# A change to a kernel

A Trainium2 kernel in Tile. Each change is traced through the code before it is run; then its result is given, and at the end why.

## The inputs

From the reference program:

~~~python
D_MODEL = 1024
BATCH = 1
SEQ = 1024
DEPTH = 1
N_Q_HEADS = 8
N_KV_HEADS = 2
HEAD_DIM = 64
WINDOW = 128
ATTN_BLOCK = WINDOW
ROPE_THETA = 10000.0
MLSTM_HEADS = 4
MLSTM_HEAD_DIM = 128
MLSTM_CHUNK = 64
CONV_WIDTH = 4
D_FF = -(-8 * D_MODEL // (3 * 256)) * 256
NORM_EPS = 1e-6
ATTN_Q_WIDTH = N_Q_HEADS * HEAD_DIM
ATTN_KV_WIDTH = N_KV_HEADS * HEAD_DIM
MLSTM_WIDTH = MLSTM_HEADS * MLSTM_HEAD_DIM
IN_SPLIT_SIZES = (ATTN_Q_WIDTH, ATTN_KV_WIDTH, ATTN_KV_WIDTH,
                  MLSTM_WIDTH, MLSTM_WIDTH, MLSTM_WIDTH, MLSTM_WIDTH,
                  MLSTM_HEADS, MLSTM_HEADS, D_MODEL, D_MODEL)
IN_WIDTH = sum(IN_SPLIT_SIZES)
RET_HEADS = 8
DSA_HEADS = 8
RET_WIDTH = RET_HEADS * HEAD_DIM
DSA_WIDTH = DSA_HEADS * HEAD_DIM
MIX_WIDTH = RET_WIDTH + DSA_WIDTH
IDX_HEADS = 8
IDX_DIM = 64
TOPK_MAX = 256
RET_CHUNK = 128
Q_BLOCK = 128
D_FF_2 = 2816
CONV_WIDTH_2 = 3
EPS = 1e-6
_drawn_inputs = setup_inputs
def setup_inputs(seed=0):
    out = dict(first_inputs(seed))
    for name, value in second_inputs(seed + 1).items():
        if name != "x":
            out[name + "_2"] = value
    return out
def setup_inputs(seed=0):
    import zlib
    import numpy as np
    out = dict(_drawn_inputs(seed))
    spreads = {}
    factors = {'conv_b': 8.0,
     'attn_sinks': 7.722,
     'mix_norm_post_2': 4.027,
     'ffn_norm_pre_2': 3.753,
     'ffn_norm_post_2': 5.511,
     'conv_b_2': 7.57}
    for name, (base, spread) in spreads.items():
        noise = np.random.default_rng([zlib.crc32(name.encode()), seed]).standard_normal(out[name].shape)
        drawn = base * np.exp(spread * noise) if base else spread * noise
        out[name] = __import__('jax').numpy.asarray(drawn.astype(out[name].dtype))
    for name, factor in factors.items():
        out[name] = (out[name] * factor).astype(out[name].dtype)
    return out
~~~

## The kernel

This version passes the check below. Parts that the changes do not touch are left out, as marked.

~~~python
import itertools
import math
from contextlib import ExitStack
import numpy as np
import concourse.bass as bass
from concourse import mybir
F32 = mybir.dt.float32
F32R = mybir.dt.float32r
BF16 = mybir.dt.bfloat16
I32 = mybir.dt.int32
AF = mybir.ActivationFunctionType
ALU = mybir.AluOpType
AX = mybir.AxisListType
P = 128
S = 1024
D = 1024
NT = S // P
KT = D // P
NF = 22
EPS = 1e-6
HALF = 512
# ... lines 22 to 29 left out
KAPPA = 0.25 / math.sqrt(128.0)
# ... lines 31 to 37 left out
_rest = 2 * math.pi
for _i in range(5):
    _p = math.floor(_rest * 2.0 ** (5 + 8 * _i)) / 2.0 ** (5 + 8 * _i) if _i < 4 else float(np.float32(_rest))
    TWO_PI.append(_p)
# ... lines 42 to 47 left out
class Steps:
    def __init__(self):
        self.now, self.due, self.quota = 0, {}, 0.0
    def at(self, lag, fn, early=False):
        self.due.setdefault((self.now + lag, early), []).append(fn)
    def run(self, early=False):
        for fn in self.due.pop((self.now, early), []):
            fn()
class Builder:
    def __init__(self, tc, I, out, dbg=None):
        self.tc, self.nc, self.I, self.out, self.dbg = tc, tc.nc, I, out, dbg or {}
    def pool(self, es, name, bufs=1, space=None):
        kw = dict(name=name, bufs=bufs, reuse_waits="tile")
        if space is not None:
            kw["space"] = space
        return es.enter_context(self.tc.tile_pool(**kw))
    def setup(self, es):
        nc = self.nc
        self.big = self.pool(es, "big", 3)
        self.wp = self.pool(es, "wp")
        self.cp = self.pool(es, "cp")
        self.rows = self.pool(es, "rows", 3)
        self.psp = es.enter_context(self.tc.tile_pool(name="psp", bufs=8, space=bass.MemoryType.PSUM))
        self.dram = es.enter_context(self.tc.tile_pool(name="dram", bufs=1, space=bass.MemoryType.DRAM))
        self.ident = self.cp.tile([P, P], F32, name="ident")
# ... lines 73 to 79 stand in the diff
        nc.sync.dma_start(self.ccol, self.I["c"])
        self.mhalf = self.cp.tile([P, 8], F32, name="mhalf")
        nc.vector.memset(self.mhalf, -0.5)
        self.zeros = self.cp.tile([P, 8], F32, name="zeros")
        nc.vector.memset(self.zeros, 0.0)
    def ps(self):
        return self.psp.tile([P, 512], F32, tag="pa", bufs=3, name="pa")
    def pd(self):
        return self.psp.tile([P, 512], F32, tag="pd", bufs=4, name="pd")
    def bigtile(self, shape, dt):
        return self.big.tile(shape, dt, tag="big", name="big")
    def mm3(self, ps, lh, ll, rh, rl, start, stop):
        mm = self.nc.tensor.matmul
        mm(ps, lh, rh, start=start, stop=False)
        mm(ps, lh, rl, start=False, stop=False)
        mm(ps, ll, rh, start=False, stop=stop)
    def row(self, src):
        t = self.rows.tile([P, D], F32, tag="row", name="row")
        self.nc.sync.dma_start(t, src.partition_broadcast(P))
        return t
    def rstd(self, pool, ssum, n, width, eps=EPS):
        nc = self.nc
        v = pool.tile([P, width], F32, tag="rs_v", bufs=8, name="rs_v")
        nc.vector.tensor_scalar(v, ssum, 1.0 / n, eps, op0=ALU.mult, op1=ALU.add)
# ... lines 104 to 127 stand in the diff
        W = {("o", i): w for i, w in enumerate(w0)}
        src = lambda kind, i: self.I["wu"][UNITS[names.get(kind, kind)] + i]
        grow, arow, shift = rows
# ... lines 131 to 136 stand in the diff
                slot()
                steps.run()
                steps.now += 1
        def load(tb, x):
            xin = pool.tile([P, D], F32, tag="xin", bufs=2, name="xin")
            nc.sync.dma_start(xin, x[tb * P : (tb + 1) * P, :])
            return xin
        def square(x, ss):
            junk = pool.tile([P, D], BF16, tag="junk", bufs=1, name="junk")
# ... lines 146 to 167 stand in the diff
            c = slice(u * 256, (u + 1) * 256)
            nc.vector.tensor_mul(mix[:, tb, c], ps[:, :256], grow[:, c])
# ... lines 170 to 184 stand in the diff
        for tb, ps in held.items():
            part(0, tb, ps)
        first = [tb for tb in (5, 6, 7, 0, 1, 2, 3, 4) if tb not in held] if held else list(range(NT))
# ... lines 188 to 194 stand in the diff
        hidden, acc = {}, []
        rows2 = rows2()
        def gate_up(f):
            w = W["gu", f]
            prev, pss, cs = [None, None], {}, {}
            def convolve(h, j, ps):
                col = j * NF + f
                wc = [self.cols[:, C_CONV2W + i * 2 * NF + col : C_CONV2W + i * 2 * NF + col + 1] for i in range(3)]
                bc = self.cols[:, C_CONV2B + col : C_CONV2B + col + 1]
                raw = pool.tile([P, 2 + HALF], F32, tag=f"raw{j}", bufs=2, name="craw")
                if h == 0:
                    nc.gpsimd.memset(raw[:, 0:2], 0.0)
                else:
                    nc.gpsimd.tensor_copy(raw[:, 0:2], prev[j][:, HALF : HALF + 2])
                prev[j] = raw
                nc.scalar.activation(raw[:, 2:], ps, AF.Copy)
                cv = cs[j] = pool.tile([P, HALF], F32, tag=f"cv{j}", bufs=2, name="cv")
                nc.scalar.activation(cv, ps, AF.Identity, scale=wc[2], bias=bc)
                nc.vector.scalar_tensor_tensor(cv, raw[:, 1 : 1 + HALF], wc[1], cv, op0=ALU.mult, op1=ALU.add)
                nc.vector.scalar_tensor_tensor(cv, raw[:, 0:HALF], wc[0], cv, op0=ALU.mult, op1=ALU.add)
            def product(h):
                if f not in hidden:
                    hidden[f] = hid_tile([P, 2, S])
                hi, lo = (hidden[f][:, i, h * HALF : (h + 1) * HALF] for i in range(2))
                g, u = (cs[0], cs[1]) if conv else (pss[0], pss[1])
                sg = pool.tile([P, HALF], F32, tag="sg", bufs=2, name="sg")
                nc.scalar.activation(sg, g, AF.Silu)
                nc.vector.tensor_mul(sg, sg, u)
                nc.scalar.activation(hi, sg, AF.Copy)
                nc.gpsimd.tensor_tensor(out=lo, in0=sg, in1=hi.bitcast(F32), op=ALU.subtract)
            def slot(h, j, half):
                if half == 0:
                    pss[j] = self.pd()
                for k in range(4 * half, 4 * half + 4):
                    c = slice(k * 256 + j * P, k * 256 + (j + 1) * P)
                    self.mm3(pss[j], w[0][:, c], w[1][:, c], mid[h][:, 0, k, :], mid[h][:, 1, k, :], k == 0, k == KT - 1)
                if half:
                    if conv:
                        convolve(h, j, pss[j])
                    if j:
                        product(h)
            return [lambda h=h, j=j, half=half: slot(h, j, half) for h in range(2) for j in range(2) for half in range(2)]
        def down(gs, tb, c):
            if not acc:
                acc.append(self.bigtile([P, NT, D], F32))
            ps = self.pd()
            fs = [2 * g + i for g in gs for i in range(2)]
            tok = slice(tb * P, (tb + 1) * P)
            for n, f in enumerate(fs):
                w = W["dn", f // 2]
                cw = slice(f % 2 * D + c * 512, f % 2 * D + (c + 1) * 512)
                self.mm3(ps, hidden[f][:, 0, tok], hidden[f][:, 1, tok], w[0][:, cw], w[1][:, cw], n == 0, n == len(fs) - 1)
            a = acc[0][:, tb, c * 512 : (c + 1) * 512]
            if gs[0] == 0:
                nc.vector.tensor_copy(a, ps)
            else:
                nc.vector.tensor_add(a, a, ps)
# ... lines 252 to 270 stand in the diff
        for g in range(G - 1 if ahead is None else G - 2):
            n = min(NF, 2 * g + 3)
# ... lines 273 to 279 stand in the diff
            for tb in range(NT):
# ... lines 281 to 287 stand in the diff
                ss = column("ss2", 2)
                halves = [slice(c * 512, (c + 1) * 512) for c in range(2)]
                ys = []
                for c, h in enumerate(halves):
                    down((g,), tb, c)
                    square(a[:, h], ss[:, c : c + 1])
                    y = pool.tile([P, HALF], F32, tag="sg", bufs=2, name="sg")
                    nc.gpsimd.tensor_tensor(out=y, in0=a[:, h], in1=rows2[0][:, h], op=ALU.mult)
                    ys.append(y)
                st = column("ss")
                nc.vector.tensor_add(st, ss[:, 0:1], ss[:, 1:2])
                r = self.rstd(pool, st, D, 1)
                for y, h in zip(ys, halves):
                    nc.vector.scalar_tensor_tensor(x[:, h], y, r, x[:, h], op0=ALU.mult, op1=ALU.add)
                    nc.sync.dma_start(x_dst[tb * P :, h], x[:, h])
            run([lambda tb=tb: slot(tb) for tb in range(NT - 1)] + [end])
# ... lines 304 to 324 stand in the diff
        lead = [lambda tb=tb: fn(tb, self.tok_major(nxt, tb, *W[unit], 256)) for tb in range(NT)]
        for i, tb in enumerate(range(n, NT)):
            slots += [lambda tb=tb: second(tb), lead[i]]
        slots += lead[NT - n :]
        k = NT - n + 2 * n
        at = {0: lambda: fetch("dn", G - 1, (1, 2, 2, 3)), 4: lambda: fetch(*unit, (k - 4, k - 4, k - 3, k - 3)),
              k + 3: lambda: fetch(*then, range(4, 8))}
        run([(lambda i=i, s=s: (at.get(i, int)(), s())) for i, s in enumerate(slots)])
        assert not steps.due
        return nxt, W[then]
    def column_sums(self, acc):
        pss = [self.pd() for _ in range(2)]
        for k in range(KT):
            self.nc.tensor.matmul(pss[k // 4][:, k % 4 * P : (k % 4 + 1) * P], acc[:, k * P : (k + 1) * P], self.ones, start=True, stop=True)
        return pss
    def ada_rest(self, j):
        nc = self.nc
        tile = lambda: self.rows.tile([P, D], F32, tag="row", name="row")
        g = (R_GPOSTM, None, R_GPREF, R_GPOSTF)[j]
        c0 = D * (2 + j)
        acc = tile()
        nc.gpsimd.memset(acc, 0.0)
        nc.sync.dma_start(acc[0:1, :], self.I["b_ada"][:, c0 : c0 + D])
        raws = []
        for k in range(KT + 1):
            if k < KT:
                raws.append(tile())
                nc.sync.dma_start(raws[k], self.I["w_ada"][k * P : (k + 1) * P, c0 : c0 + D])
# ... lines 353 to 369 stand in the diff
        nc, I = self.nc, self.I
        xt = self.bigtile([P, KT, S], F32)
        stg = [self.bigtile([P, 4, 2048], F32) for _ in range(2)]
        acc = pool.tile([P, 2048], F32, name="ada_acc")
        ss = pool.tile([P, NT], F32, name="n1_ss")
        eps = pool.tile([P, 1], F32, name="n1_eps")
        nc.gpsimd.memset(eps, EPS)
        nc.gpsimd.memset(acc, 0.0)
        xs = []
        ada = lambda k: nc.sync.dma_start(stg[k // 4][:, k % 4, :], I["w_ada"][k * P : (k + 1) * P, 0:2048])
        for tb in range(NT):
            xin = pool.tile([P, D], F32, tag="xin", bufs=6, name="xin")
            nc.sync.dma_start(xin, I["x"][tb * P : (tb + 1) * P, :])
            xs.append(xin)
            if tb == 5:
                self.load_rope(gp)
                nc.sync.dma_start(acc[0:1, :], I["b_ada"][:, 0:2048])
            if tb >= 5:
                ada(tb - 5)
        for k in range(3, KT):
            ada(k)
        def stat(tb):
            junk = pool.tile([P, D], BF16, tag="junk", bufs=1, name="junk")
            m = ss[:, tb : tb + 1]
            nc.scalar.activation(junk, xs[tb], AF.Square, scale=D ** -0.5, accum_out=m)
            nc.gpsimd.tensor_tensor(out=m, in0=m, in1=eps, op=ALU.add)
            nc.gpsimd.tensor_tensor(out=m, in0=m, in1=self.mhalf[:, 0:1], op=ALU.pow)
        def scale(tb):
            nc.scalar.activation(xs[tb], xs[tb], AF.Copy, scale=ss[:, tb : tb + 1])
        def turn(tb):
            for g in range(2):
                ps = self.ps()
                for k in range(4):
                    kt = g * 4 + k
                    nc.tensor.transpose(ps[:, k * P : (k + 1) * P], xs[tb][:, kt * P : (kt + 1) * P], self.ident)
                nc.scalar.activation(xt[:, g * 4 : g * 4 + 4, tb * P : (tb + 1) * P], ps.rearrange("p (k t) -> p k t", k=4), AF.Copy)
        pipeline(NT, [stat, scale, turn])
        rope_rest = self.rope_tables(pool)
        halves = [slice(0, D), slice(D, 2 * D)]
        for k in range(KT):
            for c in halves if k == KT - 1 else (slice(0, 2 * D),):
                nc.vector.scalar_tensor_tensor(acc[:, c], stg[k // 4][:, k % 4, c], self.ccol[:, k : k + 1], acc[:, c], op0=ALU.mult, op1=ALU.add)
        ab = gp.tile([P, 2, KT], F32, name="n1_ab")
        for i in range(2):
            pss = self.column_sums(acc[:, halves[i]])
            for q, ps in enumerate(pss):
                c = slice(q * 4, q * 4 + 4)
                src = ps.rearrange("p (k t) -> p k t", k=4)[:, :, 0]
                if i == 0:
                    nc.vector.tensor_copy(ab[:, 1, c], src)
                else:
                    nc.vector.scalar_tensor_tensor(ab[:, 0, c], src, 1.0, self.cols[:, C_GPREM + q * 4 : C_GPREM + q * 4 + 4], op0=ALU.add, op1=ALU.mult)
        rope_rest()
        return xt, ab
    def modulate(self, xt, ab, big, h, k):
        nc = self.nc
        src = xt[:, k, h * HALF : (h + 1) * HALF]
        a, b = ab[:, 0, k : k + 1], ab[:, 1, k : k + 1]
        nc.vector.tensor_scalar(src, src, a, b, op0=ALU.mult, op1=ALU.add)
        hi = big[:, 0, k, :]
        nc.scalar.activation(hi, src, AF.Copy)
        return lambda: nc.vector.tensor_tensor(out=big[:, 1, k, :], in0=src, in1=hi.bitcast(F32), op=ALU.subtract)
    def tok_major(self, bigs, tb, wh, wl, n):
        big, tok = bigs[tb // 4], slice(tb % 4 * P, (tb % 4 + 1) * P)
        ps = self.pd()
        for k in range(KT):
            w = slice(k * n, (k + 1) * n)
            self.mm3(ps[:, :n], big[:, 0, k, tok], big[:, 1, k, tok], wh[:, w], wl[:, w], k == 0, k == KT - 1)
        return ps
    def weights_later(self, steps, src, lags, n=2048, lo_engine=None, dst=None):
        nc = self.nc
        raw = self.wp.tile([P, n], F32, tag="raw", bufs=1, name="raw")
        nc.sync.dma_start(raw, src)
        w = []
        m = n // len(lags)
        def piece(i):
            if i == 0:
                for tag in ("whi", "wlo"):
                    w.append(dst([P, n]) if dst else self.wp.tile([P, n], F32R, tag=tag, bufs=2, name=tag))
            c = slice(i * m, (i + 1) * m)
            nc.scalar.activation(w[0][:, c], raw[:, c], AF.Copy)
            (lo_engine or nc.gpsimd).tensor_tensor(out=w[1][:, c], in0=raw[:, c], in1=w[0][:, c].bitcast(F32), op=ALU.subtract)
        for i, lag in enumerate(lags):
            steps.at(lag, lambda i=i: piece(i), early=True)
# ... lines 454 to 481 left out
        for h, dst in enumerate(dsts):
            nc.scalar.activation(
                dst[:, :, tb * P : (tb + 1) * P], ps[:, h * 256 : (h + 1) * 256].rearrange("p (v t) -> p v t", t=P), AF.Copy)
    def split_heads(self, src):
        nc = self.nc
        st = self.t2k("qs", F32R)
# ... lines 488 to 492 left out
    def stack_heads(self, st, dst, dve=False):
        nc = self.nc
        ps = self.ps()
# ... lines 496 to 506 left out
    def rope_tables(self, tmp):
# ... lines 508 to 515 left out
        for scale in (4096.0, 1.0):
# ... lines 517 to 520 left out
        cs = self.rows.tile([P, 2, NT, 64], F32, tag="row", name="cs1")
# ... lines 522 to 536 left out
    def swa_keys(self, steps, kt, va, gates):
        nc = self.nc
        def project(tb, ps):
# ... lines 540 to 542 left out
            st = self.t2k("ks", F32R)
# ... lines 544 to 546 left out
    def swa_unit(self, steps, g, kt, va):
        nc = self.nc
        sink, nsink = self.sinks[:, g * 4 : (g + 1) * 4], self.nsinks[:, g * 4 : (g + 1) * 4]
        def project(tb, ps):
# ... lines 551 to 556 left out
            def turn():
                it["qt"] = self.t2k("qt", F32R)
                self.stack_heads(it["q"], it["qt"])
# ... lines 560 to 582 left out
            def scale():
                den = it["den"]
                nc.vector.reciprocal(den, den)
                for a in range(2):
                    s = it["s"][a][:, : 2 * n].rearrange("p (j t) -> p j t", j=2)
                    nc.gpsimd.tensor_tensor(out=s, in0=s, in1=den[:, 2 * a : 2 * a + 2, None].to_broadcast([P, 2, n]), op=ALU.mult)
# ... lines 589 to 607 left out
            def finish():
                yt = self.t1k("yt")
                nc.scalar.activation(yt, it["y"][:, :256], AF.Copy)
                nc.sync.dma_start(self.ya[:, 2 * g : 2 * g + 2, tb * P : (tb + 1) * P], yt.rearrange("p (j t) -> p j t", j=2))
# ... lines 612 to 619 left out
    def mlstm_gates(self, gates, pool):
        nc = self.nc
        H = 4
        rows = self.bigtile([P, 8, S], F32)
        ig, f, e, b, m, t5 = (rows[0:H, i, :] for i in range(6))
        for kind, dst in enumerate((ig, f)):
# ... lines 626 to 632 left out
        nc.scalar.activation(e, e, AF.Exp, scale=-1.0)
# ... lines 634 to 639 left out
        nc.scalar.activation(e, e, AF.Ln, bias=1.0)
# ... lines 641 to 675 left out
        for c in range(2):
# ... lines 677 to 679 left out
            src = ps.rearrange("p (t k r) -> p t k r", t=4, k=4)
# ... lines 681 to 683 left out
        ps = self.ps()
# ... lines 685 to 688 left out
    def mlstm_units(self, pool, p):
        nc = self.nc
        big = self.bigtile([P, 8 * S], F32)
# ... lines 692 to 694 left out
        def conv(w, j, h, ps):
# ... lines 696 to 711 left out
        st = {"qk": qk, "tho": tho}
        def values(tb, ps):
            if tb == 0:
                st["v1"] = pool().tile([P, NT, 2, 130], F32, tag="v1", bufs=1, name="v1")
# ... lines 716 to 720 left out
    def mlstm_pair(self, steps, pool, p, st):
# ... lines 722 to 724 left out
        sts, kws, nums, ys = {}, {}, {}, {}
# ... lines 726 to 794 left out
        def finish(h, c):
            num, (mv, fac) = nums[h], ys[h]
            if c == 0:
                ys[h, "p"] = [self.ps(), self.ps()]
            pys = ys[h, "p"]
            y = self.t1k("lny")
            for j in range(2):
                nc.vector.tensor_scalar(y[:, j * P : (j + 1) * P], num[:, c, j, 0:128], mv[:, c, j, 0:1], fac[:, c, j : j + 1],
                                        op0=ALU.subtract, op1=ALU.mult)
            nc.vector.scalar_tensor_tensor(y, tho[:, h * 4 + c, :], 1.0, y, op0=ALU.add, op1=ALU.mult)
            def turn():
                for j in range(2):
                    nc.tensor.transpose(pys[j][:, c * P : (c + 1) * P], y[:, j * P : (j + 1) * P], self.ident)
                if c == 3:
                    for j in range(2):
                        yt = self.t2k("lnt")
                        hd = 2 * p + j
                        nc.vector.tensor_scalar(yt, pys[j], self.cols[:, C_NORMW + hd : C_NORMW + hd + 1], 0.5, op0=ALU.mult, op1=ALU.mult)
                        nc.sync.dma_start(self.ym[:, hd, h * HALF : (h + 1) * HALF], yt)
            steps.at(1, turn)
# ... lines 815 to 825 left out
        self.nc.scalar.activation(tg, ps, AF.Tanh, scale=0.5)
# ... lines 827 to 829 left out
        raw = self.rows.tile([P, S], F32, tag="row", name="yraw")
# ... lines 831 to 833 left out
    def merge_unit(self, steps, out, u):
        nc = self.nc
        ts = {}
        def fetch(j, h):
            f, tok = 2 * u + j, slice(h * HALF, (h + 1) * HALF)
            ts[j, h] = []
            for b in range(2):
                tg = self.mx.tile([P, HALF], F32, tag=f"mtg{b}", bufs=3 - b, name="mtg")
                nc.sync.dma_start(tg, (self.tga, self.tgm)[b][:, f, tok])
                ts[j, h].append(tg)
# ... lines 844 to 862 left out
    def block1_mixer(self):
# ... lines 864 to 870 left out
        steps = Steps()
        seq = [("qa", 0), ("qa", 1)]
# ... lines 873 to 886 left out
        with ExitStack() as es:
# ... lines 888 to 923 left out
                    pss = [self.pd() if h == 0 else self.psp.tile([P, 512], F32, tag="py", bufs=1, name="py") if q == 3 else self.ps() for q in range(4)]
# ... lines 925 to 935 left out
            for i, (name, u) in enumerate(seq):
# ... lines 937 to 964 left out
                else:
                    if name[:4] == "pair":
                        fn, pace = (lambda j, h, ps: conv(u, j, h, ps)), 0.38
                    else:
# ... lines 969 to 979 left out
                        fn, pace = (lambda j, h, ps: self.branch_gate((self.tga, self.tgm)[p], u, j, h, ps)), 0.38
# ... lines 981 to 1004 left out
    def load_block1_consts(self, pool):
        nc, I = self.nc, self.I
# ... lines 1007 to 1026 left out
    def load_block2_consts(self, pool):
        nc, I = self.nc, self.I
# ... lines 1029 to 1037 left out
    def index_unit(self, steps, kit):
        nc = self.nc
        def project(tb, ps):
# ... lines 1041 to 1044 left out
            st = self.t2k("ks", F32R)
# ... lines 1046 to 1048 left out
    def index_scores(self, steps, u, kit, qring, isc):
        nc = self.nc
        def project(tb, ps):
# ... lines 1052 to 1055 left out
            def scores(h):
                hd = 4 * u + h
                rl = self.rows.tile([P, S], F32, tag="row", name="rl")
# ... lines 1059 to 1063 left out
                sg = self.wsgn[:, tb, hd : hd + 1]
# ... lines 1065 to 1076 left out
    def top_k(self, isc):
# ... lines 1078 to 1087 left out
        for i, tb in enumerate(tbs):
# ... lines 1089 to 1126 left out
        lo, hi, up = (tile(k, I32) for k in ("lo", "hi", "up"))
        lo, hi, ua = lo[:, a0:], hi[:, a0:], up[:, a0:]
        nc.vector.tensor_scalar(lo, ta, 0xFFFF, None, op0=ALU.bitwise_and)
        nc.vector.tensor_scalar(lo, lo, 1.0, None, op0=ALU.add)
        nc.vector.tensor_scalar(hi, ta, 16, 0xFFFF, op0=ALU.logical_shift_right, op1=ALU.bitwise_and)
        nc.vector.tensor_scalar(ua, lo, 16, None, op0=ALU.logical_shift_right)
        nc.vector.tensor_tensor(out=hi, in0=hi, in1=ua, op=ALU.add)
        nc.vector.tensor_scalar(lo, lo, 0xFFFF, None, op0=ALU.bitwise_and)
        nc.vector.scalar_tensor_tensor(ua, hi, 16, lo, op0=ALU.logical_shift_left, op1=ALU.bitwise_or)
# ... lines 1136 to 1148 left out
        for i, tb in reversed(list(enumerate(tbs))):
# ... lines 1150 to 1152 left out
            eq = self.rows.tile([P, S], F32, tag="row", name="tk_eq")
            cum = self.rows.tile([P, S], F32, tag="row", name="tk_cum")
# ... lines 1155 to 1166 left out
    def retention_units(self, steps, g):
        nc = self.nc
        big = self.bigtile([P, 8 * S], F32)
# ... lines 1170 to 1176 left out
        def turn(v, dst, tb):
            ps = self.ps()
            for j in range(2):
                nc.tensor.transpose(ps[:, j * P : (j + 1) * P], v[:, j * P : (j + 1) * P], self.ident)
            nc.scalar.activation(dst[:, :, tb * P : (tb + 1) * P], ps[:, :256].rearrange("p (j t) -> p j t", j=2), AF.Copy)
# ... lines 1182 to 1192 left out
        def gates(tb, ps):
# ... lines 1194 to 1207 left out
            st = self.t2k("rst")
            steps.at(1, scores)
            steps.at(3, lambda: outputs(tb, gt, st.rearrange("p (j e c) -> p j e c", j=2, e=2)))
        def outputs(tb, gt, st):
# ... lines 1212 to 1214 left out
            for j in range(2):
                if tb:
                    nc.tensor.matmul(po[:, j * P : (j + 1) * P], qT[:, j, tok], R[:, j * P : (j + 1) * P], start=True, stop=False, skip_group_check=True)
                for e in range(2):
                    c0 = j * P + e * 64
                    nc.tensor.matmul(po[:, c0 : c0 + 64], st[:, j, e, :], rv[:, tb, c0 : c0 + 64], start=tb == 0, stop=True, skip_group_check=True)
            if tb < NT - 1:
# ... lines 1222 to 1226 left out
                gv = gtab.rearrange("p j d -> p (j d)")
# ... lines 1228 to 1237 left out
            ss = self.mx.tile([P, 4], F32, tag="rss", bufs=2, name="rss")
# ... lines 1239 to 1247 left out
        def finish(tb, o):
            ps = self.ps()
            for j in range(2):
                nc.tensor.transpose(ps[:, j * P : (j + 1) * P], o[:, j * P : (j + 1) * P], self.ident)
            yt = self.t1k("ryt")
            nc.scalar.activation(yt, ps[:, :256], AF.Copy)
            nc.sync.dma_start(self.ret[:, 2 * g : 2 * g + 2, tb * P : (tb + 1) * P], yt.rearrange("p (j t) -> p j t", j=2))
# ... lines 1255 to 1260 left out
    def sparse_load(self, steps, k, qts, lags, dve=False):
        res = {}
        def load(tb, qt, lags):
            q, st = [], {}
            def fetch():
                q.append(self.rows.tile([P, 512], F32, tag="row", name="daq"))
                self.nc.sync.dma_start(q[0], self.aq[tb * P : (tb + 1) * P, :])
            def split(c):
                st[c] = self.split_heads(q[0][:, c * 256 : (c + 1) * 256])
            steps.at(lags[0], fetch)
            for c in range(2):
                steps.at(lags[1 + 2 * c], lambda c=c: split(c))
                steps.at(lags[2 + 2 * c], lambda c=c: self.stack_heads(st[c], qt[:, c * 512 : (c + 1) * 512], dve))
        for i, tb in enumerate((NT - 1 - k, k)):
# ... lines 1275 to 1277 left out
    def sparse_pair(self, steps, k, qts, sring, pring, isc, out):
# ... lines 1279 to 1304 left out
        def scale(s, den):
            nc.vector.reciprocal(den, den)
            o = 0
            for i, tb in enumerate(tbs):
                n = (tb + 1) * P
                nc.gpsimd.tensor_tensor(out=s[:, o : o + n], in0=s[:, o : o + n], in1=den[:, i : i + 1].to_broadcast([P, n]), op=ALU.mult)
                o += n
        def turn(h, s):
            pt = pts[h] = next(pring)
            for c, c0 in enumerate(range(0, NT + 1, 4)):
                m = min(4, NT + 1 - c0)
                ps = self.ps()
                for b in range(m):
                    nc.tensor.transpose(ps[:, b * P : (b + 1) * P], s[:, (c0 + b) * P : (c0 + b + 1) * P], self.ident)
                dst = pt[:, c0 * P : (c0 + m) * P]
                if c == 1:
                    nc.vector.tensor_copy(dst, ps[:, : m * P])
                else:
                    nc.scalar.activation(dst, ps[:, : m * P], AF.Copy)
# ... lines 1324 to 1326 left out
                    pos[tb] = self.psp.tile([P, 512], F32, tag="py", bufs=1, name="py") if tb == tbs[0] else self.pd()
# ... lines 1328 to 1337 left out
        def finish(tb):
            src = pos[tb].rearrange("p (k t) -> p k t", k=4)
            tok = slice(tb % 4 * P, (tb % 4 + 1) * P)
            hi = out[tb // 4][:, 0, 4:8, tok]
            nc.scalar.activation(hi, src, AF.Copy)
            nc.vector.tensor_sub(out[tb // 4][:, 1, 4:8, tok], src, hi.bitcast(F32))
        return head
    def block2_mixer(self, bigs, w):
# ... lines 1346 to 1348 left out
        with ExitStack() as es:
# ... lines 1350 to 1373 left out
            units = [("kx", 0), ("iq", 0), ("iq", 1), ("aq", 1)] + [(n, g) for g in range(2) for n in ("rq", "rk", "rv", "rg")]
            ret = None
            quota = 0
            for i, (name, g) in enumerate(units):
                tbs = range(2 if name == "iq" else 0, NT)
                m = len(tbs)
                if name == "kx":
                    fn = self.index_unit(steps, kit)
                elif name == "iq":
                    fn = self.index_scores(steps, g, kit, qring, isc)
                elif name == "aq":
                    fn = self.sparse_queries(g)
                else:
                    if name == "rq":
                        ret = self.retention_units(steps, g)
                    fn = ret[name]
                nxt = units[i + 1] if i + 1 < len(units) else ("wout2", 0)
                w2 = self.weights_later(steps, wu(*nxt), range(m - 4, m))
                for tb in tbs:
                    if name == "aq" and tb == 3:
                        topk = self.top_k(isc)
                    if (name, g) == ("rg", 1) and tb == 2:
                        out = [self.bigtile([P, 2, KT, HALF], F32R)]
                        load = lambda k, lags: self.sparse_load(steps, k, [out[k // 2][:, i, k % 2 * 2 : k % 2 * 2 + 2, :] for i in range(2)], lags, k > 0)
                        qts = load(0, ((1, 2, 4, 3, 5), (2, 3, 5, 5, 7)))
                    steps.run(early=True)
# ... lines 1400 to 1404 left out
                    fn(tb, self.tok_major(bigs, tb, *w, 256))
                    steps.run()
# ... lines 1407 to 1412 left out
            out.append(self.bigtile([P, 2, KT, HALF], F32R))
            def ret_part(i, eng):
                h, kt = divmod(i, 4)
                raw = self.rows.tile([P, HALF], F32, tag="row", name="rraw")
                nc.sync.dma_start(raw, self.ret[:, kt, h * HALF : (h + 1) * HALF])
                hi = out[h][:, 0, kt, :]
                nc.scalar.activation(hi, raw, AF.Copy)
                eng.tensor_tensor(out=out[h][:, 1, kt, :], in0=raw, in1=hi.bitcast(F32), op=ALU.subtract)
            for k in range(NT // 2):
                head = self.sparse_pair(steps, k, qts, sring, pring, isc, out)
                for h in range(8):
                    if h == 0 and k < NT // 2 - 1:
                        nxt = load(k + 1, ((0, 1, 3, 5, 7), (3, 4, 6, 8, 10)))
                    if (k, h) == (0, 2):
                        w2 = self.weights_later(steps, wu("wout2", 1), range(4, 8))
                    steps.run(early=True)
                    head(h)
                    steps.run()
# ... lines 1431 to 1433 left out
                qts = nxt
# ... lines 1435 to 1437 left out
            while steps.due:
                steps.run(early=True)
                if len(held) < 3:
                    held[len(held)] = self.tok_major(out, len(held), *w, 256)
                steps.run()
                steps.now += 1
        return out, held, (w, w2)
    def run(self):
        I = self.I
        vec = lambda i: self.row(I["rowvecs"][i : i + 1, :])
        mod = lambda i: self.row(self.modrow[i : i + 1, :])
        with ExitStack() as es:
            self.setup(es)
            x1 = self.dram.tile([S, D], F32, name="x1_d")
            x2 = self.dram.tile([S, D], F32, name="x2_d")
            x3 = self.dram.tile([S, D], F32, name="x3_d")
            self.aq = self.dram.tile([S, 512], F32, name="aq_d")
            ET = mybir.EngineType
            es.enter_context(self.tc.manual_schedule(engines={ET.PE, ET.DVE, ET.Activation, ET.Pool}))
            bigs, w0 = self.block1_mixer()
            with ExitStack() as es2:
                pool = self.pool(es2, "of1")
                def queries(tb, ps):
                    if tb == 0:
                        self.mx, self.rings = pool, (6, 0)
                        cs = self.rows.tile([P, 2, NT, 64], F32, tag="row", name="cs2")
# ... lines 1464 to 1470 stand in the diff
                pool = self.pool(es2, "of2")
                self.dense(pool, bigs, held, w0, {"o": "wout2", "gu": "gu2", "dn": "dn2"}, x2, x3, self.out,
                           (vec(R_MPOST2), vec(R_FPRE2), None), lambda: (vec(R_FPOST2), None), True)
INV_FREQ = (np.float64(10000.0) ** (-np.arange(32) / 32.0)).astype(np.float32)
def _unit(w, cols):
    w = w[:, cols]
    return np.ascontiguousarray(w.reshape(-1, P, w.shape[1]).transpose(1, 0, 2)).reshape(P, -1)
def _pairs(w, n, width=256):
    return [_unit(w, slice(i * width, (i + 1) * width)) for i in range(n)]
def _gate_up(g, u):
    return [_unit(np.concatenate([g[:, i * P : (i + 1) * P], u[:, i * P : (i + 1) * P]], 1), slice(None)) for i in range(NF)]
def _down(w):
    return [_unit(w[i * 256 : (i + 1) * 256], slice(None)) for i in range(NF // 2)]
def _unit_table():
    t, n = {}, 0
    for name, count in (("qa", 2), ("pair0", 4), ("pair1", 4), ("ga", 4), ("gm", 4), ("br", 4), ("wout", 4), ("gu", NF),
                        ("dn", NF // 2), ("kx", 1), ("iq", 2), ("aq", 2), ("rq", 2), ("rk", 2), ("rv", 2), ("rg", 2),
# ... lines 1488 to 1491 left out
UNITS = _unit_table()
def host_arrays(inp):
# ... lines 1494 to 1496 left out
    def add(name, units):
        assert UNITS[name] == sum(len(g) for g in groups)
        groups.append(units)
    w = a["w_in"][0]
    add("qa", _pairs(w[:, 0:512], 2))
    for p in range(2):
        add(f"pair{p}", [_unit(w, slice(768 + j * 512 + p * 256, 768 + j * 512 + (p + 1) * 256)) for j in range(4)])
# ... lines 1504 to 1506 left out
    add("br", [np.concatenate([x, y], 1) for x, y in zip(_pairs(wa, 4), _pairs(wm, 4))])
    add("wout", _pairs(a["w_out"][0], 4))
    add("gu", _gate_up(a["w_ffn_gate"][0], a["w_ffn_up"][0]))
    add("dn", _down(a["w_ffn_down"][0]))
    w2 = a["w_in_2"][0]
    kx = np.concatenate([w2[:, 3200:3264], w2[:, 2560:2624], w2[:, 3264:3272], w2[:, 2624:2688], np.zeros((D, 56), f)], 1)
    add("kx", [_unit(kx, slice(None))])
    add("iq", _pairs(w2[:, 2688:3200], 2))
    add("aq", _pairs(w2[:, 2048:2560], 2))
    for j, n in enumerate(("rq", "rk", "rv", "rg")):
# ... lines 1517 to 1523 left out
    o["wu0"] = _unit(np.concatenate([w[:, 512:768], w[:, 2816:2824]], 1), slice(None))
    o["x"] = a["x"][0]
    o["rowvecs"] = np.concatenate(
        [a["b_ada"][0].reshape(6, D)]
# ... lines 1528 to 1532 left out
    o["c"] = np.ascontiguousarray(a["c"][0].reshape(KT, P).T)
# ... lines 1534 to 1544 left out
    o["ident"] = np.eye(P, dtype=f)
# ... lines 1546 to 1574 left out
~~~

## The check

Each version is built for the chip and then run in the instruction-level simulator with its race detector on. The run must end, and the outputs must be finite and agree with the reference within bounds. A version can fail by a data race, a semaphore race, a deadlock, NaN or inf, wrong values, a read of memory that it has not written, or a refusal by the build. The simulator fills memory that was never written with NaN and refuses most reads of bytes that still belong to an earlier tile. Tile gives a tile its slot at its first write; tiles of one tag take their slots in the order in which the code first writes them, while other ready work may be reordered; a deadlock over slots is found when the kernel is built.

## Change 1, to the kernel above

~~~diff
--- before.py
+++ after.py
@@ -73,7 +73,6 @@
         nc.sync.dma_start(self.ident, self.I["ident"])
         self.cols = self.cp.tile([P, NCOLS], F32, name="cols")
         nc.sync.dma_start(self.cols, self.I["cols"])
-        self.shift_f = self.cp.tile([P, KT], F32, name="shift_f")
         self.ones = self.cp.tile([P, P], F32, name="ones")
         nc.vector.memset(self.ones, 1.0)
         self.ccol = self.cp.tile([P, KT], F32, name="ccol")
@@ -104,24 +103,16 @@
         r = pool.tile([P, width], F32, tag="rs_r", bufs=8, name="rs_r")
         nc.gpsimd.tensor_tensor(out=r, in0=v, in1=self.mhalf[:, :width], op=ALU.pow)
         return r
-    def transpose_split(self, x, c0, tbl, big, kt0, nkt, shift=None):
+    def transpose_split(self, x, tbl, big, kt0, nkt):
         nc = self.nc
         for g in range(0, nkt, 4):
-            n = min(4, nkt - g)
             ps = self.ps()
-            for k in range(n):
-                nc.tensor.transpose(ps[:, k * P : (k + 1) * P], x[:, c0 + (g + k) * P : c0 + (g + k + 1) * P], self.ident)
-            src = ps[:, : n * P].rearrange("p (k t) -> p k t", k=n)
-            hi = big[:, 0, kt0 + g : kt0 + g + n, tbl * P : (tbl + 1) * P]
-            lo = big[:, 1, kt0 + g : kt0 + g + n, tbl * P : (tbl + 1) * P]
-            if shift is None:
-                nc.scalar.activation(hi, src, AF.Copy)
-                nc.vector.tensor_sub(lo, src, hi.bitcast(F32))
-            else:
-                for k in range(n):
-                    col = shift[:, kt0 + g + k : kt0 + g + k + 1]
-                    nc.scalar.activation(hi[:, k], src[:, k], AF.Identity, bias=col)
-                    nc.vector.scalar_tensor_tensor(lo[:, k], src[:, k], col, hi[:, k].bitcast(F32), op0=ALU.add, op1=ALU.subtract)
+            for k in range(4):
+                nc.tensor.transpose(ps[:, k * P : (k + 1) * P], x[:, (g + k) * P : (g + k + 1) * P], self.ident)
+            src = ps.rearrange("p (k t) -> p k t", k=4)
+            hi, lo = (big[:, i, kt0 + g : kt0 + g + 4, tbl * P : (tbl + 1) * P] for i in range(2))
+            nc.scalar.activation(hi, src, AF.Copy)
+            nc.vector.tensor_sub(lo, src, hi.bitcast(F32))
     def dense(self, pool, bigs, held, w0, names, x_src, x_mid, x_dst, rows, rows2, conv, ahead=None):
         nc = self.nc
         steps = Steps()
@@ -131,6 +122,8 @@
         mid, nxt = [], []
         def fetch(kind, i, lags, **kw):
             W[kind, i] = self.weights_later(steps, src(kind, i), lags, **kw)
+        def after(lag, fn):
+            steps.at(math.ceil(lag), fn, early=lag != int(lag))
         def run(slots):
             for slot in slots:
                 steps.run(early=True)
@@ -146,22 +139,26 @@
             nc.scalar.activation(junk[:, : x.shape[1]], x, AF.Square, accum_out=ss)
         def column(tag, width=1):
             return pool.tile([P, width], F32, tag=tag, bufs=8, name=tag)
-        def residual(tb, y, r, xin, dst, nrow):
+        def residual(tb, y, r, xin, dst, row, shift, lags):
             ss = column("ss")
             def add():
-                nc.vector.scalar_tensor_tensor(xin, y, r, xin, op0=ALU.mult, op1=ALU.add)
-                nc.sync.dma_start(dst[tb * P : (tb + 1) * P, :], xin)
-                if nrow is not None:
-                    square(xin, ss)
-                    steps.at(0, scale)
-            def scale():
-                r2 = self.rstd(pool, ss, D, 1)
-                steps.at(1, lambda: nc.vector.scalar_tensor_tensor(y, xin, r2, nrow, op0=ALU.mult, op1=ALU.mult), early=True)
-            steps.at(1, add, early=True)
-        def turn(x, tb, dst, shift=None):
+                x = xin()
+                nc.vector.scalar_tensor_tensor(x, y, r, x, op0=ALU.mult, op1=ALU.add)
+                nc.sync.dma_start(dst[tb * P : (tb + 1) * P, :], x)
+                if row is not None:
+                    square(x, ss)
+                    after(lags[1], lambda: scale(x, self.rstd(pool, ss, D, 1)))
+            def scale(x, r2):
+                def apply():
+                    nc.vector.scalar_tensor_tensor(y, x, r2, row, op0=ALU.mult, op1=ALU.mult)
+                    if shift is not None:
+                        nc.gpsimd.tensor_tensor(out=y, in0=y, in1=shift, op=ALU.add)
+                after(lags[2], apply)
+            after(lags[0], add)
+        def turn(x, tb, dst):
             if tb % 4 == 0:
                 dst.append(self.bigtile([P, 2, KT, HALF], F32R))
-            self.transpose_split(x[:, tb, :], 0, tb % 4, dst[-1], 0, KT, shift)
+            self.transpose_split(x[:, tb, :], tb % 4, dst[-1], 0, KT)
         mix = self.bigtile([P, NT, D], F32)
         sss = pool.tile([P, NT, 4], F32, name="mss")
         def part(u, tb, ps):
@@ -170,15 +167,18 @@
             square(ps[:, :256], sss[:, tb, u : u + 1])
         def proj(u, tb):
             def slot():
-                xin = load(tb, x_src) if u == 3 else None
                 part(u, tb, self.tok_major(bigs, tb, *W["o", u], 256))
                 if u == 3:
+                    xin = load(tb, x_src)
                     ss = column("ss")
                     nc.vector.reduce_sum(ss, sss[:, tb, :], axis=AX.X)
-                    residual(tb, mix[:, tb, :], self.rstd(pool, ss, D, 1), xin, x_mid, arow)
-                    if tb % 4 == 3:
+                    residual(tb, mix[:, tb, :], self.rstd(pool, ss, D, 1), lambda: xin, x_mid, arow, shift, (1, 2, 2.5))
+                    if tb == 3:
                         for i in range(4):
-                            steps.at(i + 1, lambda t=tb - 3 + i: turn(mix, t, mid, shift), early=True)
+                            after(2 * i + 0.5, lambda t=i: turn(mix, t, mid))
+                    if tb == 7:
+                        for i in range(4):
+                            after((i if shift is None else 2 * i) + 0.5, lambda t=4 + i: turn(mix, t, mid))
             return slot
         def hid_tile(shape):
             return pool.tile(shape, F32R, tag="hid", bufs=3 if conv else 4, name="hid")
@@ -188,7 +188,7 @@
         slots = [(0, tb) for tb in first] + [(1, tb) for tb in range(NT)]
         slots += [(2, 0), (2, 1), (3, 0), (3, 1)] + [(u, tb) for tb in range(2, NT) for u in (2, 3)]
         calls = {(1, 0): lambda: fetch("o", 2, (1, 2, 3, 4)), (1, 5): lambda: fetch("o", 3, (3, 3, 4, 4)),
-                 (3, 1): lambda: fetch("gu", 0, (4, 5, 6, 7), dst=hid_tile)}
+                 (3, 1): lambda: fetch("gu", 0, (4, 5, 6, 7), dst=hid_tile), (2, 6): lambda: fetch("gu", 1, (4, 5, 6, 7))}
         if ("o", 1) not in W:
             calls[0, 0] = lambda: fetch("o", 1, range(4, 8))
         run([(lambda s=s: (calls.get(s, int)(), proj(*s)())) for s in slots])
@@ -252,19 +252,20 @@
         def both(gs, tb):
             for c in range(2):
                 down(gs, tb, c)
-        def finish(tb, xin, nrow):
+        def finish(tb, xin, row):
             a = acc[0][:, tb, :]
             ss = column("ss")
             square(a, ss)
-            r = self.rstd(pool, ss, D, 1)
-            nc.gpsimd.tensor_tensor(out=a, in0=a, in1=rows2[0], op=ALU.mult)
-            residual(tb, a, r, xin, x_dst, nrow)
-        def units(seq, after):
+            def scale():
+                r = self.rstd(pool, ss, D, 1)
+                nc.gpsimd.tensor_tensor(out=a, in0=a, in1=rows2[0], op=ALU.mult)
+                residual(tb, a, r, xin, x_dst, row, None, (1, 1, 1))
+            after(1, scale)
+        def units(seq, nxt_unit):
             for i, (kind, n) in enumerate(seq):
-                u = (seq + after)[i + 1 : i + 2]
                 slots = gate_up(n) if kind == "gu" else [lambda tb=tb: both((n,), tb) for tb in range(NT)]
-                if u:
-                    fetch(*u[0], range(4, 8))
+                if (kind, n) != ("gu", 0):
+                    fetch(*(seq + [nxt_unit])[i + 1], range(4, 8))
                 run(slots)
         seq, ready = [], 0
         G = NF // 2
@@ -273,7 +274,13 @@
             seq += [("gu", f) for f in range(ready, n)] + [("dn", g)]
             ready = n
         seq += [("gu", f) for f in range(ready, NF)]
-        units(seq, [("dn", G - 1 if ahead is None else G - 2)])
+        if not conv:
+            a, b = gate_up(0), gate_up(1)
+            run(a[:4] + b[:4] + a[4:])
+            fetch("gu", 2, range(4))
+            run(b[4:])
+            seq = seq[2:]
+        units(seq, ("dn", G - 1 if ahead is None else G - 2))
         if ahead is None:
             g = G - 1
             xs = self.bigtile([P, NT, D], F32)
@@ -281,7 +288,7 @@
                 nc.sync.dma_start(xs[:, tb, :], x_mid[tb * P : (tb + 1) * P, :])
             def slot(tb):
                 both((g,), tb)
-                finish(tb, xs[:, tb, :], None)
+                finish(tb, lambda: xs[:, tb, :], None)
             def end():
                 tb = NT - 1
                 a, x = acc[0][:, tb, :], xs[:, tb, :]
@@ -304,21 +311,18 @@
             return None, None
         g = (G - 2, G - 1)
         (unit, then), fn = ahead
+        def end(tb):
+            xin = []
+            steps.at(1, lambda: xin.append(load(tb, x_mid)), early=True)
+            finish(tb, lambda: xin[0], rows2[1])
+            after(5.5, lambda: turn(acc[0], tb, nxt))
         def merged(tb, c):
-            if c == 0:
-                xins[tb] = load(tb, x_mid)
             down(g, tb, c)
             if c:
-                finish(tb, xins[tb], rows2[1])
-                turn_later(tb)
+                end(tb)
         def second(tb):
-            xin = load(tb, x_mid)
             both(g[1:], tb)
-            finish(tb, xin, rows2[1])
-            turn_later(tb)
-        def turn_later(tb):
-            steps.at(5 if tb >= 5 else 4, lambda: turn(acc[0], tb, nxt), early=True)
-        xins = {}
+            end(tb)
         n = 5
         slots = [lambda tb=tb: both(g[:1], tb) for tb in range(n, NT)]
         slots += [lambda tb=tb, c=c: merged(tb, c) for tb in range(n) for c in range(2)]
@@ -353,17 +357,17 @@
             if k:
                 nc.vector.scalar_tensor_tensor(acc, raws[k - 1], self.ccol[:, k - 1 : k], acc, op0=ALU.mult, op1=ALU.add)
                 yield
-        if g is None:
-            for q, ps in enumerate(self.column_sums(acc)):
-                nc.scalar.activation(self.shift_f[:, q * 4 : q * 4 + 4], ps.rearrange("p (k t) -> p k t", k=4)[:, :, 0], AF.Copy)
-            return
-        gv = tile()
-        nc.sync.dma_start(gv[0:1, :], self.I["rowvecs"][g : g + 1, :])
+        if g is not None:
+            gv = tile()
+            nc.sync.dma_start(gv[0:1, :], self.I["rowvecs"][g : g + 1, :])
         for c in range(2):
             cs = slice(c * 512, (c + 1) * 512)
             ps = self.pd()
             nc.tensor.matmul(ps, self.ones, acc[:, cs], start=True, stop=True)
-            nc.vector.scalar_tensor_tensor(acc[0:1, cs], ps[0:1, :], 1.0 if j == 2 else 0.0, gv[0:1, cs], op0=ALU.add, op1=ALU.mult)
+            if g is None:
+                nc.vector.tensor_copy(acc[0:1, cs], ps[0:1, :])
+            else:
+                nc.vector.scalar_tensor_tensor(acc[0:1, cs], ps[0:1, :], 1.0 if j == 2 else 0.0, gv[0:1, cs], op0=ALU.add, op1=ALU.mult)
             yield
         nc.sync.dma_start(self.modrow[j : j + 1, :], acc[0:1, :])
     def first_norm(self, pool, gp):
@@ -1464,7 +1468,7 @@
                         self.nc.sync.dma_start(cs, I["cossin2"])
                         self.cos, self.sin = cs[:, 0], cs[:, 1]
                     self.sparse_queries(0)(tb, ps)
-                bigs, w0 = self.dense(pool, bigs, {}, w0, {"o": "wout", "gu": "gu", "dn": "dn"}, I["x"], x1, x2, (mod(0), mod(2), self.shift_f),
+                bigs, w0 = self.dense(pool, bigs, {}, w0, {"o": "wout", "gu": "gu", "dn": "dn"}, I["x"], x1, x2, (mod(0), mod(2), mod(1)),
                                       lambda: (mod(3), vec(R_MPRE2)), False, ((("aq", 0), ("kx", 0)), queries))
             bigs, held, w0 = self.block2_mixer(bigs, w0)
             with ExitStack() as es2:
~~~

### Trace

1. The diff in its order.
   - `setup`: drops the tile `shift_f`.
   - `transpose_split`: loses `c0` and `shift`; always four transposes into one `pa` bank, an ACT copy to hi, a DVE subtract to lo.
   - `dense`: adds `after(lag, fn)`, which rounds the lag up and runs early when it is fractional.
   - `residual`: takes `xin` as a callable, a `shift` row and three lags. Touches tags `xin`, `ss`, `rs_v`, `rs_r` and tile `mix`.
   - `proj`: loads `xin` after the projection; new lags `(1, 2, 2.5)`; new times for `turn` into `mid`.
   - `calls`: fetches `gu` 1 at slot (2, 6).
   - `finish`, `units`: extra lag of 1; the first fetch is skipped for `gu` 0.
   - Non-conv gate/up: units 0 and 1 interleaved.
   - Ahead tail: `end(tb)` loads x one slot later, turn at lag 5.5.
   - `ada_rest`: j = 1 now writes a `modrow` row.
   - `run`: `mod(1)` replaces `shift_f`, a third live `row` tile.

2. `transpose_split`. `x[:, tb, :]` is [128, 1024]; g is 0 and 4, and each bank takes 4 × 128 fp32 = 512 columns, one 2 KiB bank. The hi view is written by ACT before DVE reads it. One PSUM tensor operand in the DVE subtract, the other in SBUF, is legal. Nothing is left unwritten.

3. `ada_rest` for j = 1. `acc` is fully zeroed, then accumulated. The ones-matmul writes all of `ps`, and DVE copies partition 0 of each half to `acc[0:1, cs]`. The DMA then writes `modrow[1:2]`, which `mod(1)` reads. The extent of `modrow` is on a left-out line, but row 3 is read by `mod(3)`, so row 1 is within it. The generator's driver is left out too.

4. Row slots. `rows` has 3 buffers, now filled by grow, arow and shift. `rows2()` makes two more, taking the first two as they are released. Does that hold up a producer? The second waits for the last read of arow, in the apply for tb 7, which does not need any DMA issued after `rows2()`. No cycle here.

5. Slot numbers for the first `dense` (held is empty): (0, tb) are 0–7, (1, tb) are 8–15, then (2,0)=16, (2,1)=17, (3,0)=18, (3,1)=19, (2,2)=20, (3,2)=21, (2,3)=22, (3,3)=23, and so on to (3,7)=31. In `run` each number performs early steps, the slot, late steps.

6. Weights. `gu` 0 is fetched at 19, pieces at 23–26, into two `hid` slots. `gu` 1 is fetched at 28, pieces at 32–35. Its `raw` slot is free after 26, and its `whi`/`wlo` slots are those of `o` 2, last read at 30. Slots 32–35 are `a[:4]`, 36–39 are `b[:4]`, so `gu` 1 is complete before use. `hid` has 4 buffers: two for weights, then hidden[0], hidden[1]. `gu` 2 is fetched at 44 with pieces 44–47, and hidden[2] comes after `a[4:]` has freed the weights. This closes.

7. The residual chain. A slot at t with lags `(1, 2, 2.5)`: `after(lags[0], add)` gives t+1 late. Inside it, `after(lags[1], ...)` gives t+3 late. Inside that, `after(lags[2], apply)` has ceil 3 and early, so t+6 early. `apply` reads `x`, the `xin` tile, so `xin` lives from its DMA at t until t+6.

8. Turns against `apply`, first block. tb 0: apply at 24 early, turn at 23+1 = 24 early. Both are in one list; apply was appended at 21, turn at 23, so apply comes first. tb 1: 25 and 26. tb 3: 29 and 30. tb 7: 37 and 38. The order is right here.

9. `xin` slots. `load` has `tag="xin", bufs=2`. How many are live at once? tb 0 loads at 18, tb 1 at 19, tb 2 at 21. The third tile needs the slot of the first, which is released only by the last access of tb 0's tile:
   - `nc.vector.scalar_tensor_tensor(y, x, r2, row, ...)`, traced at 24 early.
   - tb 2's `add`, `nc.vector.scalar_tensor_tensor(x, y, r, x, ...)`, is traced at 22 late and reads the tile the third load fills.

   Both are on DVE, which is listed in `manual_schedule(engines={ET.PE, ET.DVE, ET.Activation, ET.Pool})`, so the code's order stands. The Trainium skill's PSUM page also says that the VectorE queue is strict FIFO.

10. Following the cycle. DVE at 22: add(2) waits for the DMA of xin(2). That DMA waits for the release of xin(0). The release waits for apply(0) at 24, which stands behind add(2) on DVE. Can anything break it? The apply for tb 0 could not be issued earlier: it is created only in `scale` at 21 with lag 3. A third buffer is not there, and the pool's other tags do not lend slots. The removed code had add at t+1 early, scale at t+1 late, apply at t+2 early: apply(0) at 20, before the load at 21. So the new lags create the cycle. A middle trip agrees: tb 3 (t = 23) has apply at 29, while tb 5 (t = 27) has add at 28 late.

11. Second block, shift None. With last slot L, tb 6 is at L−2 and applies at L+4; its turn is at ceil(2.5) = L+3. tb 7 applies at L+6 and turns at L+4. Both transposes would take `mix` before the norm is applied, giving finite wrong tokens 768–1023. The `xin` cycle recurs there too, with loads at the same spacing.

12. Ahead tail. x is loaded at lag 1 early; `finish` calls `scale` at 1 late, `add` at 2, rstd at 3, apply at 4 late; turn at 6 early. With `second` every two slots, the load for tb+2 is traced at +5, after +4, so its pair of slots suffices. In the merged run spacing is also two slots. This closes.

13. Weighing. The slot cycle in step 10 holds with DVE kept in the code's order, and it is met in the first block, when the kernel is built. The late apply of step 11 would yield wrong values only if a run got that far. The forecast is a deadlock over the `xin` slots.

Verdict before the run: it deadlocks (chance of passing: 3 in 100).

### Result

The version deadlocked.

~~~text
DeadlockException: Deadlock detected!
Tile row_7571 (needed by I-7572, InstDMACopy from kernel.py::97) is waiting for a slot of tag 'row' (without tag= or offset=, a tile's tag is its name) of pool 'rows' (bufs=3); all of that tag's slots are held by row_6426, row_6428, row_6430.
Tile xin_7114 (needed by I-7115, InstDMACopy from kernel.py::135) is waiting for a slot of tag 'xin' (without tag= or offset=, a tile's tag is its name) of pool 'of1' (bufs=2); all of that tag's slots are held by xin_7002, xin_7041.
Tile raw_7405 (needed by I-7406, InstDMACopy from kernel.py::446) is waiting for a slot of tag 'raw' (without tag= or offset=, a tile's tag is its name) of pool 'wp' (bufs=1); all of that tag's slots are held by raw_7011.
If the tiles on a line above must be live at the same time, raise bufs= for their tag or give some of them another tag.
  line 1575, in kernel: with tile.TileContext(nc) as tc:
~~~

## Trying a fix

Steps 9 and 10: `xin_7114` is tb 2's load, while `xin_7002` and `xin_7041` hold both slots; the `row` and `raw` lines follow from it. Lags `(1, 2, 2.5)` set it off. `apply` must also precede step 11's turns, and the final `run` must reach tb 6's delayed `add`.

~~~diff
--- before.py
+++ after.py
@@ -173,5 +173,5 @@
                     ss = column("ss")
                     nc.vector.reduce_sum(ss, sss[:, tb, :], axis=AX.X)
-                    residual(tb, mix[:, tb, :], self.rstd(pool, ss, D, 1), lambda: xin, x_mid, arow, shift, (1, 2, 2.5))
+                    residual(tb, mix[:, tb, :], self.rstd(pool, ss, D, 1), lambda: xin, x_mid, arow, shift, (1, 1, 1))
                     if tb == 3:
                         for i in range(4):
@@ -308,5 +308,5 @@
                     nc.vector.scalar_tensor_tensor(x[:, h], y, r, x[:, h], op0=ALU.mult, op1=ALU.add)
                     nc.sync.dma_start(x_dst[tb * P :, h], x[:, h])
-            run([lambda tb=tb: slot(tb) for tb in range(NT - 1)] + [end])
+            run([lambda tb=tb: slot(tb) for tb in range(NT - 1)] + [end, int])
             return None, None
         g = (G - 2, G - 1)
~~~

Apply for tb 0 falls at 21 late, ahead of tb 2's add at 22 late, so two `xin` buffers suffice. In the second block tb 7 applies at L+3 late and turns at L+4 early. The extra `int` slot runs tb 6's add, which otherwise stays due after `end` and leaves output rows 768 to 895 unwritten. No tile grows. The left-out driver of `ada_rest` and its two added yields remain the main risk. Chance of passing: 85 in 100.

The patched version passed the check.

The pass confirms that the patched version builds without the slot cycle and gives right values; it was not run on a chip. The patch cures the fault, and gives up the longer wait: `apply` moves from t+6 early to t+3 late. The `int` slot rests on the printed `run` and was not tested alone. The forecast's risk over the driver of `ada_rest` rested on left-out lines and did not come about.

## Why change 1 failed

Tile frees a slot only after the last access of the tile in it, and `manual_schedule` keeps VectorE in code order. So a reader of the third load may not stand before the last reader of the first. Before the change `apply` came at t+2 early, which for tb 0 is 20, ahead of the load at 21, so two buffers sufficed.

The second fault follows a different rule: `steps.run` runs only what is due at the present slot, and `run` ends with its slots. In the last tail, tb 6 at slot N has its `scale` at N+1 late, beside `end`, and that sets `add` for N+2, which no slot reaches. Before the change `add` fell at N+1 early. The branch returns without checking `steps.due`, so the build would not have reported it. The deadlock came first, so no run showed this fault by itself; the `int` slot supplies N+2.

On a chip. The build stops while the instructions are being ordered, so no program exists and nothing reaches a chip.

The trace in hindsight. The forecast was right, by the right cause. Steps 7, 9 and 10 decided it.

Step 12 is false in "the load for tb+2 is traced at +5, after +4" for tb 3 and 4. Counted from 0 at the start of that `run`, `merged(4, 1)` is at slot 12 and `second(5)` at 13, so the load for tb 5 is at 14 early, +4, ahead of `apply` for tb 3 at 14 late. The load for tb 6 is likewise at 16 early, ahead of `apply` for tb 4 at 16 late. No cycle follows, since the `add` for tb 5 is at 15 late and that for tb 6 at 17 late.

The trace followed the extra lag of `finish` only through the ahead tail. It did not count the slots left after tb 6 in the tail without `ahead`, where that tile's `add` is lost.

Step 11's early turns in the second block were not run; the patched version lacks them, with `apply` for tb 6 and 7 at L+1 and L+3 late before turns at L+3 and L+4 early.

Step 3 took the `modrow` extent from the read by `mod(3)`; the generator's driver stayed on left-out lines.

To carry over. When a change lengthens the lags between a tile's load and its last read on an engine kept in code order, count the loads of that tag, from that tile's own onward, that have a reader on that engine traced before that last read; a count above its `bufs` makes a cycle if, as with `xin` here, the tiles of that tag are last read on that engine in the order of their loads. A load alone ahead of it, started on an engine not kept in code order (`nc.sync` here), as in the ahead tail, makes none. Then follow each lengthened lag to the end of its run, and check that a slot is left in which its last step falls due.
